# A change to a kernel

A Trainium2 kernel in raw Bass. Each change is traced through the code before it is run; then its result is given, and at the end why.

## The inputs

From the reference program:

~~~python
D_MODEL = 2048
BATCH = 1
SEQ = 512
DEPTH = 1
DEC_BATCH = 8
DEC_SEQ = 8
PAST_LEN = 4096
PAGE_SIZE = 128
D_MIX = D_MODEL
HEAD_DIM = 128
A_WIDTH = D_MIX // 2
A_HEADS = A_WIDTH // HEAD_DIM
B_WIDTH = D_MIX - A_WIDTH
B_GROUPS = B_WIDTH // HEAD_DIM
CHUNK = 128
CONV_W = 3
D_FF = ((8 * D_MODEL) // 3 + 255) // 256 * 256
IN_COLS = 2 * A_WIDTH + 3 * B_WIDTH
EPS = 1e-6
kernel_name = "hybrid_chunk_sgu_shortconv_convffn_step"
_drawn_inputs = setup_inputs
def setup_inputs(seed: int = 0) -> dict:
    key = jax.random.key(seed)
    ks = jax.random.split(key, 24)
    f32 = jnp.float32
    nrm = lambda k, s, sc=1.0: (jax.random.normal(k, s, f32) * sc)
    gain = lambda k, s: 1.0 + 0.1 * jax.random.normal(k, s, f32)
    return {
        "x_prompt": nrm(ks[0], (BATCH, SEQ, D_MODEL)),
        "x_sample": nrm(ks[1], (DEC_BATCH, DEC_SEQ, D_MODEL)),
        "state_conv_mix": nrm(ks[2], (DEPTH, DEC_BATCH, CONV_W - 1, B_WIDTH)),
        "state_conv_ffn": nrm(ks[3], (DEPTH, DEC_BATCH, CONV_W - 1, D_FF)),
        "norm_mix_g": gain(ks[4], (DEPTH, D_MODEL)),
        "w_in": nrm(ks[5], (DEPTH, D_MODEL, IN_COLS), D_MODEL ** -0.5),
        "sgu_norm_g": gain(ks[6], (DEPTH, A_WIDTH)),
        "w_s": nrm(ks[7], (DEPTH, A_HEADS, CHUNK, CHUNK), CHUNK ** -0.5),
        "b_s": gain(ks[8], (DEPTH, A_HEADS, CHUNK)),
        "conv_mix_w": nrm(ks[9], (DEPTH, CONV_W, B_WIDTH), CONV_W ** -0.5),
        "conv_mix_b": nrm(ks[10], (DEPTH, B_WIDTH), 0.01),
        "out_norm_a_g": gain(ks[11], (DEPTH, A_WIDTH)),
        "out_norm_b_g": gain(ks[12], (DEPTH, B_WIDTH)),
        "w_out": nrm(ks[13], (DEPTH, D_MIX, D_MODEL), D_MIX ** -0.5),
        "norm_ffn_g": gain(ks[14], (DEPTH, D_MODEL)),
        "w_gate": nrm(ks[15], (DEPTH, D_MODEL, D_FF), D_MODEL ** -0.5),
        "w_up": nrm(ks[16], (DEPTH, D_MODEL, D_FF), D_MODEL ** -0.5),
        "conv_ffn_w": nrm(ks[17], (DEPTH, CONV_W, D_FF), CONV_W ** -0.5),
        "conv_ffn_b": nrm(ks[18], (DEPTH, D_FF), 0.01),
        "w_down": nrm(ks[19], (DEPTH, D_FF, D_MODEL), D_FF ** -0.5),
        "final_norm_g": gain(ks[20], (D_MODEL,)),
    }
def setup_inputs(seed=0):
    import zlib
    import numpy as np
    out = dict(_drawn_inputs(seed))
    spreads = {}
    factors = {'conv_mix_b': 8.0, 'conv_ffn_b': 8.0}
    for name, (base, spread) in spreads.items():
        noise = np.random.default_rng([zlib.crc32(name.encode()), seed]).standard_normal(out[name].shape)
        drawn = base * np.exp(spread * noise) if base else spread * noise
        out[name] = __import__('jax').numpy.asarray(drawn.astype(out[name].dtype))
    for name, factor in factors.items():
        out[name] = (out[name] * factor).astype(out[name].dtype)
    return out
~~~

## The kernel

This version passes the check below. Parts that the changes do not touch are left out, as marked.

~~~python
from contextlib import ExitStack
import concourse.bass as bass
from concourse import mybir
F32 = mybir.dt.float32
F32R = mybir.dt.float32r
ALU = mybir.AluOpType
ACT = mybir.ActivationFunctionType
ds = bass.ds
P = 128
def build_layer(nc, x_prompt, x_sample, state_conv_mix, state_conv_ffn, norm_mix_g, w_in, sgu_norm_g,
                w_s, b_s, conv_mix_w, conv_mix_b, out_norm_a_g, out_norm_b_g, w_out, norm_ffn_g,
                w_gate, w_up, conv_ffn_w, conv_ffn_b, w_down, final_norm_g,
                y_prompt, y_sample, new_mix_prompt, new_ffn_prompt, new_mix_sample, new_ffn_sample,
                new_chunk_v):
    _, SEQ, DM = x_prompt.shape
    NB, NS, _ = x_sample.shape
    FF = w_gate.shape[2]
    AW = sgu_norm_g.shape[1]
    assert w_s.shape[2] == P and AW % P == 0 and conv_mix_b.shape[1] == AW and DM == 2 * AW
    SAMP = NB * NS
    T = SEQ + SAMP
    HALF = T // 2
    KT = DM // P
    HEADS = AW // P
    TB = SEQ // P
    FT = FF // P
    PK = KT // 2
    PJ = KT // 2
    STD = 4
    PAIRS = FT // 2
    VISITS = KT // 2
    CHUNKS = ((0, 3), (3, 3), (6, 4), (10, 4), (14, 4), (18, 4))
# ... lines 33 to 48 left out
    with ctx:
# ... lines 50 to 122 left out
        facc = sb("facc", [P, T], at=zpad_at)
        ident = sb("ident", [P, P])
        ones_r = sb("ones_r", [P, P], F32R)
        ones = ones_r[:, :].bitcast(F32)
        mix_rows = sb("mix_rows", [P, ROWS, HEADS])
        vecs = sb("vecs", [P, 104])
        small = sb("small", [P, 32])
# ... lines 130 to 144 left out
        SLOT = JM * 2 * HALF * 4
# ... lines 146 to 154 left out
        out_nat = sb("out_nat", [P, TB + 1, DM], at=h_at + 4 * SLOT)
# ... lines 156 to 158 left out
        rms_nat = small[:, 8:8 + TB + 1]
        eps_t = small[:, 16:17]
        blk_mask = small[0:SAMP, 24:24 + NB]
        xg_bufs = [scaled, u_gelu, rms, rb]
        fin_g = [rms, rb]
        fin_sq = [u_gelu, vn]
        G_MIX, G_FFN, G_FIN, G_SGU, G_OUT, MIX_W, MIX_B = 0, 16, 32, 48, 56, 72, 96
        ps = psum("ps", [P, 8, 512])
# ... lines 167 to 188 left out
        bank_read = sem("bank_read")
        c_filled = sem("c_filled")
        d_filled = sem("d_filled")
        d_read = sem("d_read")
# ... lines 193 to 272 left out
        fsq_ready = sem("fsq_ready")
        fg_ready = sem("fg_ready")
        facc_done = sem("facc_done")
        f_t = sem("f_t")
        f_ready = sem("f_ready")
        fssq_done = sem("fssq_done")
        frms_ready = sem("frms_ready")
        frrms_ready = sem("frrms_ready")
        out_d = sem("out_d")
        out_a = sem("out_a")
        stored = sem("stored")
        stored_sp = sem("stored_sp")
        scratch = nc.dram_tensor("xT_scratch", [P, KT * T], F32).ap()
        xp, xs = x_prompt[0], x_sample.rearrange("b s d -> (b s) d")
        zs = zpad[:, 2 + SEQ:ZP].rearrange("p (b t) -> p b t", b=NB)
        def samp8(ap):
            return ap.rearrange("p (b t) -> p b t", b=NB)
        def conv_samp(buf):
            return buf[:, SEQ:SEQ + NB * (NS + 2)].rearrange("p (b t) -> p b t", b=NB)[:, :, 2:NS + 2]
        assert CV == SEQ + NB * (NS + 2)
# ... lines 293 to 297 left out
        def visit(v):
            f0, n = CHUNKS[v // VISITS]
# ... lines 300 to 314 left out
        def act_round(r):
            return ((ue[:, 0:2, :], slice(0, 2)), (ue[:, 0:5:4, :], slice(2, 5, 2)),
                    (ue[:, 1:3, :], slice(3, 7, 3)), (ue[:, 0:1, :], slice(5, 6)))[r]
        def first_piece(i, u):
            return i * (4 * NQ) + (N0 - 4 * NQ + NQ * u)
        def banks(v):
            if v < LAST_V:
                b = 4 * (v % 2)
# ... lines 323 to 328 stand in the diff
            def load(q, c, src, first=False):
                if not first:
                    sp.wait_ge(lo_ready, q - 1)
                dst = raw[:, c % 2]
                if len(src.shape) == 3 and src.shape[2] != P:
                    dst = dst.rearrange("p (k j) c -> p k (j c)", k=4)
                sp.dma_start(dst, src).then_inc(raw_landed[c % 2], 16)
# ... lines 336 to 342 left out
            sp.dma_start(vec_nat[0:KT, :], norm_mix_g[0].rearrange("(t c) -> t c", c=P)).then_inc(gain_landed, 16)
            for tb in range(TB + 1):
                if tb < TB:
                    sp.dma_start(x_nat[tb][:, :], xp[tb * P:(tb + 1) * P, :]).then_inc(xnat_landed[tb], 16)
                else:
                    sp.dma_start(x_nat[tb][0:SAMP, :], xs).then_inc(xnat_landed[tb], 16)
# ... lines 349 to 351 left out
            with sp.Fori(1, HEADS // 2) as i:
                for s in range(2):
                    tile2(w_in, i * 2 + (HEADS + s), i * 4 + 2 * s)
            with sp.Fori(0, HEADS // 2) as i:
                for s in range(2):
                    tile2(w_in, i * 2 + s, i * 4 + (2 * HEADS + 2 * s))
            with sp.Fori(0, HEADS) as i:
                for s, part in enumerate((4, 3, 2)):
                    tile2(w_in, i + part * HEADS, i * 6 + (4 * HEADS + 2 * s))
            with sp.Fori(0, KT) as i:
# ... lines 362 to 368 left out
            def quad_loads(i, u, first=False):
                n, f = first_piece(i, u), i * 4 + u
                def part(w, e, dst, landed):
                    sp.dma_start(dst, wpart(w, f, e)).then_inc(landed, 16)
                if first:
                    sp.wait_ge(lo_ready, n - 1)
                    part(w_gate, 0, raw[:, 0], raw_landed[0])
                    sp.wait_ge(b12_read, 1)
                    part(w_up, 0, raw_c[:, :, :], c_landed)
                    part(w_up, 1, raw_d[:, :, :], d_landed)
                    sp.wait_ge(lo_ready, n)
                    part(w_gate, 1, raw[:, 1], raw_landed[1])
                else:
                    sp.wait_ge(sum_done, i * 16 + (u * 4 - 16))
                    part(w_up, 0, raw_c[:, :, :], c_landed)
                    sp.wait_ge(lo_ready, n - 2)
                    part(w_gate, 1, raw[:, 1], raw_landed[1])
                    sp.wait_ge(lo_ready, n - 1)
                    part(w_up, 1, raw_d[:, :, :], d_landed)
                    sp.wait_ge(lo_ready, n)
# ... lines 389 to 391 left out
            with sp.Fori(2, FT // 4) as i:
                for u in range(4):
                    quad_loads(i, u)
            for v in range(VISITS * len(CHUNKS)):
                f0, n, g = visit(v)
                if v == 0:
                    sp.wait_ge(stage_b_out, 16 * (PAIRS - 2))
                    sp.wait_ge(sum_done, 4 * (FT - STD) - 1)
                elif v == 1:
                    sp.wait_ge(form_landed[1], 16)
                sp.wait_ge(lo_ready, N_LAST + 4 if v == 0 else D0 if v == 1 else D0 + NQ * (v - 1))
# ... lines 403 to 419 stand in the diff
            g.memset(ident[:, :], 0.0).then_inc(consts_ready, 1)
            g.memset(mix_rows[:, :, :].rearrange("p r t -> p (r t)"), 1.0).then_inc(consts_ready, 1)
            g.memset(small[:, :], EPS).then_inc(consts_ready, 1)
            pool.wait_ge(consts_ready, 3)
            g.affine_select(out=ident[:, :], in_=ident[:, :], compare_op=ALU.not_equal, fill=1.0, base=0,
                            pattern=[[-1, P]], channel_multiplier=1).then_inc(consts_ready, 1)
# ... lines 426 to 432 left out
            rows = ((G_FFN, norm_ffn_g[0], 16), (G_FIN, final_norm_g, 16),
                    (G_SGU, sgu_norm_g[0], 8), (G_OUT, out_norm_a_g[0], 8), (G_OUT + 8, out_norm_b_g[0], 8),
                    (MIX_B, conv_mix_b[0], 8))
            for at, v, n in rows:
# ... lines 437 to 458 left out
            def square_sum(k, done, count, out=None):
# ... lines 460 to 465 left out
                g.tensor_tensor(acc[:, :], acc[:, :], psq[:, :], ALU.add).then_inc(acc_done, 1)
# ... lines 467 to 476 left out
            with pool.Fori(0, HEADS // 2) as i:
                for s in range(2):
                    pool.wait_ge(v_ready, i * 2 + (s + 1))
                    g.dma_start(vc[:, ds(i * (2 * P) + s * P, P)], v_nat[0:SAMP, s, TB, :]).then_inc(v_out[s], 16)
            def conv_pads(k, src):
                pool.wait_ge(conv_done, k)
                g.tensor_copy(zs[:, :, 0:2], src).then_inc(pads_ready, 1)
            def save_rows(k, dst, i):
                pool.wait_ge(z_ready, k + 1)
                g.tensor_copy(dst[:, 0:2, ds(i, 1)].rearrange("p r a -> p (r a)"), zpad[:, SEQ:SEQ + 2])
# ... lines 487 to 570 left out
            def add_x2(n, v):
                pool.wait_ge(bank_read, 3 * v + 3)
                g.dma_start(X[:, 2 * n:2 * n + 2, :].rearrange("p k t -> p (k t)"),
                            x2_scratch[:, 2 * n * T:(2 * n + 2) * T], accum_op=ALU.add).then_inc(x_back[n], 16)
            def sums13(v):
# ... lines 576 to 580 left out
                g.tensor_tensor(down_sum(v), down_form(v, 6), down_form(v, 5), ALU.add).then_inc(s13_ready, 1)
                g.tensor_tensor(down_form(v, 6), down_form(v, 0), down_form(v, 6), ALU.subtract).then_inc(s13_ready, 1)
            def snap_add(v, n, ready, j, half):
                pool.wait_ge(ready, v + 1)
                xt = X[:, j, half * HALF:(half + 1) * HALF]
                g.tensor_tensor(xt, xt, snaps[:, n, :], ALU.add).then_inc(snap_added, 1)
            def fin_sum(j):
                pool.wait_ge(fsq_ready, j + 1)
                pool.wait_ge(facc_done, j + 1)
                g.tensor_tensor(facc[:, :], facc[:, :], fin_sq[j % 2][:, :], ALU.add).then_inc(facc_done, 1)
# ... lines 591 to 598 left out
            for v in range(VISITS * len(CHUNKS)):
# ... lines 600 to 602 left out
                if v >= VISITS:
                    pool.wait_ge(bank_read, 3 * (v - VISITS) + 3)
# ... lines 605 to 608 left out
                if v + 1 < VISITS * len(CHUNKS):
                    sums13(v + 1)
                if v == 4:
                    pool.wait_ge(rows_staged, 1)
                    g.dma_start(new_ffn_prompt[0, 0].rearrange("r (t c) -> (r t) c", c=P), ffn_stage[0:2 * FT, 0, :]).then_inc(rows_out, 16)
                    rows = new_ffn_sample[0].rearrange("b k (t c) -> (b k t) c", c=P)
                    g.dma_start(rows[0:5 * P, :].rearrange("(n p) c -> p n c", p=P), ffn_stage[:, 1:6, :]).then_inc(rows_out, 16)
                    g.dma_start(rows[5 * P:2 * NB * FT, :], ffn_stage[0:2 * NB * FT - 5 * P, 6, :]).then_inc(rows_out, 16)
                    g.dma_start(new_mix_prompt[0, 0].rearrange("r (t c) -> (r t) c", c=P), mix_stage[0:16, 0, :]).then_inc(rows_out, 16)
                    g.dma_start(new_mix_sample[0].rearrange("b k (t c) -> (b k t) c", c=P), mix_stage[:, 1, :]).then_inc(rows_out, 16)
                if v == 5:
                    pool.wait_ge(rows_out, 5 * 16)
                    g.memset(facc[:, :], 0.0).then_inc(facc_done, 1)
# ... lines 622 to 630 left out
                elif 3 <= v <= 5:
# ... lines 632 to 634 left out
                if 1 <= ch < len(CHUNKS) - 1 and gv < 5:
                    if ch == len(CHUNKS) - 2 and gv == 0:
                        pool.wait_ge(act_stored, 16 * (3 * PAIRS + 2))
                    k = NQ * (ch + 1) + gv
                    load_form(k, piece_done, D0 + NQ * (VISITS * ch - 1) + (k - 12) % NQ + 1)
                if ch < len(CHUNKS) - 1 and gv == VISITS - 1:
                    for t in (5, 6):
                        if t == 6:
# ... lines 643 to 656 stand in the diff
            def split_hi(q, c, free=None):
                if free is not None:
                    act.wait_ge(*free)
                act.wait_ge(raw_landed[c % 2], landed(q, c))
                a.activation(w_hi[:, c % 4], raw[:, c % 2], ACT.Copy).then_inc(hi_ready, 1)
            def down_hi(m):
# ... lines 663 to 666 left out
                elif k == 1:
                    act.wait_ge(s13_ready, 2 * v + 1)
                elif k in (3, 4):
                    act.wait_ge(s24_ready, 2 * v + k - 2)
                elif k == 6:
# ... lines 672 to 675 left out
            def root(n, scale, prev):
# ... lines 677 to 679 left out
                a.activation(rms[:, 0:SEQ], ps[:, SSQ_BANK, :], ACT.Sqrt, bias=eps_t, scale=scale)
                a.activation(rms[:, SEQ:T], ssq_samp, ACT.Sqrt, bias=eps_t, scale=scale).then_inc(rms_ready, 1)
            act.wait_ge(vec_t, 1)
            a.activation(vecs[:, 0:KT], ps[:, 1, 0:KT], ACT.Copy).then_inc(vec_ready, 1)
            def x_hi(u):
                tb, kq = u // 4, u % 4
                n = P if tb < TB else SAMP
# ... lines 687 to 689 left out
            def x_square(tb):
                n = P if tb < TB else SAMP
# ... lines 692 to 695 left out
            for tb in range(TB + 1):
                n = P if tb < TB else SAMP
# ... lines 698 to 706 left out
                elif tb == 2:
# ... lines 708 to 713 left out
                elif tb == 3:
# ... lines 715 to 719 left out
            a.activation(rms_nat, ssq_nat, ACT.Sqrt, bias=eps_t, scale=1.0 / DM).then_inc(nat_ready, 1)
# ... lines 721 to 723 left out
            a.activation(rb[:, SEQ:T], ssq_samp, ACT.Copy).then_inc(rms_ready, 1)
# ... lines 725 to 755 left out
            def v_store(i, s):
                act.wait_ge(v_t, i + 1)
                a.activation(v_nat[:, s, 0:TB, :].rearrange("p b d -> p (b d)"), ps[:, T_BANK, :], ACT.Copy)
                a.activation(v_nat[0:SAMP, s, TB, :], t_samp, ACT.Copy).then_inc(v_ready, 1)
# ... lines 760 to 778 left out
            def tap2(k, w, b, prev):
# ... lines 780 to 783 left out
                a.activation(cv[:, :], zpad[:, 2:ZP], ACT.Identity, bias=b, scale=w).then_inc(tap2_done, 1)
# ... lines 785 to 828 left out
            def x2_root(half):
                act.wait_ge(ssq_done, 3 + KT + half)
                act.wait_ge(y_ready, KT)
                a.activation(rms[:, half * HALF:(half + 1) * HALF], ps[:, (SSQ_BANK, MIX_BANK)[half], 0:HALF], ACT.Sqrt,
                             bias=eps_t, scale=1.0 / DM).then_inc(rms_ready, 1)
# ... lines 834 to 854 left out
            def act_hi(j, r, first=False):
# ... lines 856 to 868 left out
                else:
                    last = isinstance(j, int) and j == PAIRS - 1
                    act.wait_ge(act_stored, j * 48 + 16 * (r + 1 - (r == 3 and not last)))
# ... lines 872 to 894 left out
            def std_quad(q):
# ... lines 896 to 909 left out
                a.activation(zs[:, :, 2:], samp8(ps[:, b + 1, SEQ - HALF:HALF]), ACT.Copy).then_inc(z_ready, 1)
# ... lines 911 to 983 left out
            for u in range(4):
                quad(FT // 4 - 1, u, last=u == 3)
# ... lines 986 to 993 left out
            def bank_snap(v, n, k, bank, done):
# ... lines 995 to 997 left out
                elif v >= 1:
                    act.wait_ge(bank_read, 3 * (v - 1) + (1, 3, 2)[n])
                a.activation(snaps[:, n, :], ps[:, bank, 0:HALF], ACT.Copy).then_inc(done, 1)
            def fill_c(v):
                gv = v % VISITS
                act.wait_ge(bank_read, 3 * (v - 2) + 3)
                if v > LAST_V:
                    act.wait_ge(d_read, v)
# ... lines 1006 to 1008 left out
            def fill_d(v):
                gv = v % VISITS
                act.wait_ge(bank_read, 3 * (v - 1) + 3 if v > LAST_V else 3 * (v - 2) + 3)
                a.activation(ps[:, banks(v)[3], 0:HALF], X[:, 2 * gv + 1, 0:HALF], ACT.Copy, scale=-1.0).then_inc(d_filled, 1)
            def take_d(v):
                act.wait_ge(piece_done, D0 + NQ * v + 6)
                a.activation(X[:, 2 * (v % VISITS) + 1, 0:HALF], ps[:, banks(v)[3], 0:HALF], ACT.Copy, scale=-1.0
                             ).then_inc(d_read, 1)
            def last_tile(j, read):
                act.wait_ge(bank_read, read)
                if j >= 2:
                    act.wait_ge(facc_done, j)
                else:
                    act.wait_ge(facc_done, 1)
                    act.wait_ge(act_stored, 16 * (3 * PAIRS + 2))
                a.activation(fin_sq[j % 2][:, :], X[:, j, :], ACT.Square).then_inc(fsq_ready, 1)
                if j >= 2:
                    act.wait_ge(f_t, j - 1)
                a.activation(fin_g[j % 2][:, :], X[:, j, :], ACT.Copy, scale=vecs[:, G_FIN + j:G_FIN + j + 1]).then_inc(fg_ready, 1)
            for v in range(VISITS * len(CHUNKS)):
# ... lines 1029 to 1036 left out
                    fill_d(v)
                down_hi(m + 4)
                bank_snap(v, 1, 1, bank_b, p5_snap)
                if v > LAST_V:
                    last_tile(2 * gv - 1, 3 * v)
                down_hi(m + 5)
                down_hi(m + 6)
# ... lines 1044 to 1049 stand in the diff
                if more:
                    down_hi(m + 7)
                    down_hi(m + 8)
                if more:
                    down_hi(m + 9)
                take_d(v)
                if v >= LAST_V:
# ... lines 1057 to 1068 stand in the diff
        def _(dve):
            v = nc.vector
            def row(buf, k):
                return buf[:, ds(k, 1), :].rearrange("p a t -> p (a t)")
            def split_lo(q, c):
                dve.wait_ge(hi_ready, q + 1)
                v.tensor_tensor(w_lo[:, c % 4], raw[:, c % 2], w_hi[:, c % 4].bitcast(F32),
# ... lines 1076 to 1082 left out
            def reciprocal_rms(n, dst):
                dve.wait_ge(rms_ready, n)
                v.reciprocal(dst[:, :], rms[:, :]).then_inc(rrms_ready, 1)
            dve.wait_ge(consts_ready, 2)
            v.tensor_copy(ones_r[:, :], mix_rows[:, :, :].rearrange("p r t -> p (r t)")[:, 0:P]).then_inc(ones_ready, 1)
            def x_lo(u):
                tb, kq = u // 4, u % 4
                n = P if tb < TB else SAMP
                at = (slice(None), slice(4 * kq, 4 * kq + 4), slice(tb * P, tb * P + n))
# ... lines 1092 to 1094 left out
            for tb in range(TB + 1):
                n = P if tb < TB else SAMP
# ... lines 1097 to 1112 left out
            for tb in range(TB - 1, TB + 1):
                n = P if tb < TB else SAMP
                v.tensor_tensor_reduce(x_nat[tb][0:n, :], x_nat[tb][0:n, :], x_nat[tb][0:n, :], 1.0, 0.0, ALU.mult, ALU.add,
                                       ssq_nat[0:n, tb:tb + 1]).then_inc(ssqd_ready, 1)
            v.tensor_copy(sel[:, :, :], ident[:, 0:NS].rearrange("p (a j) -> p a j", a=1).broadcast_to([P, NB, NS])
                          ).then_inc(sel_ready, 1)
            dve.wait_ge(nat_ready, 1)
            v.reciprocal(rms_nat, rms_nat).then_inc(rrms_ready, 1)
            dve.wait_ge(rrms_ready, 1)
            for tb in range(TB + 1):
                n = P if tb < TB else SAMP
                d = v.tensor_scalar(sq[0:n, tb * P:tb * P + n], ident[0:n, 0:n], rms_nat[0:n, tb:tb + 1], None, ALU.mult)
# ... lines 1125 to 1162 left out
            def gate_a(i):
# ... lines 1164 to 1168 left out
                v.tensor_tensor(samp8(prod[:, SEQ:T]), samp8(mix_samp),
                                bias_b[:, ds(i, 1), 0:NS].broadcast_to([P, NB, NS]), ALU.add).then_inc(mix_read, 1)
# ... lines 1171 to 1175 left out
            v.reciprocal(rv[:, :], rms[:, :]).then_inc(rrms_ready, 1)
# ... lines 1177 to 1219 left out
            def conv_taps(k, w1, w0):
                dve.wait_ge(tap2_done, k + 1)
                v.scalar_tensor_tensor(out=cv[:, :], in0=zpad[:, 1:ZP - 1], scalar=w1, in1=cv[:, :],
                                       op0=ALU.mult, op1=ALU.add).then_inc(tap1_done, 1)
                dve.wait_ge(tap1_done, k + 1)
                v.scalar_tensor_tensor(out=cv[:, :], in0=zpad[:, 0:ZP - 2], scalar=w0, in1=cv[:, :],
                                       op0=ALU.mult, op1=ALU.add).then_inc(conv_done, 1)
# ... lines 1227 to 1229 left out
            def group_b(i, first, c, last=False):
# ... lines 1231 to 1262 left out
                v.tensor_tensor(samp8(yi[:, SEQ:T]), samp8(prod[:, SEQ:T]), conv_samp(cv), ALU.mult).then_inc(y_raw, 1)
# ... lines 1264 to 1282 left out
            def w_out_tile(m, s, done=None):
# ... lines 1284 to 1286 left out
                v.tensor_tensor(xm[:, HALF:T], xm[:, HALF:T], pair(s, 1), ALU.add).then_inc(tile_read, 1)
# ... lines 1288 to 1304 left out
            v.tensor_tensor(X[:, KT - 1, 0:HALF], X[:, KT - 1, 0:HALF], pair(1, 0), ALU.add).then_inc(x2_added, 1)
            split_lo(G0 + 2, 2)
            for half in range(2):
                hs = slice(half * HALF, (half + 1) * HALF)
                dve.wait_ge(rms_ready, 3 + KT + half)
                v.reciprocal(rb[:, hs], rms[:, hs]).then_inc(rrms_ready, 1)
                if half == 0:
                    dve.wait_ge(piece_done, G0)
                    v.tensor_tensor(X[:, KT - 1, HALF:T], X[:, KT - 1, HALF:T], pair(1, 1), ALU.add).then_inc(tile_read, 1)
# ... lines 1314 to 1366 left out
            def sum1(i, u):
# ... lines 1368 to 1370 left out
                v.tensor_tensor(raw_e[:, :, :], raw_c[:, :, :], raw_d[:, :, :], ALU.add).then_inc(sum_done, 1)
# ... lines 1372 to 1445 left out
            def quad(i, u, prev=True, last=False):
# ... lines 1447 to 1469 left out
                v.tensor_tensor(zpad[:, 2:2 + HALF], ps[:, b + 2, 0:HALF], snap[:, :], ALU.add).then_inc(c11_done, 1)
# ... lines 1471 to 1475 left out
                m = SEQ - HALF
                v.tensor_tensor(zpad[:, 2 + HALF:2 + SEQ], ps[:, b + 1, 0:m], snap[:, 0:m], ALU.add)
                v.tensor_tensor(zs[:, :, 2:], samp8(ps[:, b + 1, m:HALF]), samp8(snap[:, m:HALF]),
                                ALU.add).then_inc(z_ready, 1)
                gate_conv(q)
                if last:
                    dve.wait_ge(down_landed[0], 16)
                    v.tensor_tensor(down_sum(0), down_form(0, 6), down_form(0, 5), ALU.add).then_inc(s13_ready, 1)
# ... lines 1484 to 1514 left out
            for u in range(4):
                quad(FT // 4 - 1, u, last=u == 3)
# ... lines 1517 to 1521 left out
            def add_c(vi, j):
                dve.wait_ge(piece_done, D0 + NQ * vi + 3)
                dve.wait_ge(p1_snap, vi + 1)
                v.tensor_tensor(X[:, j, 0:HALF], snaps[:, 0, :], ps[:, banks(vi)[2], 0:HALF], ALU.add).then_inc(bank_read, 1)
            def add_b(vi, j):
# ... lines 1527 to 1531 left out
                v.tensor_tensor(X[:, j, HALF:T], snaps[:, 2, :] if vi < VISITS else X[:, j, HALF:T], ps[:, banks(vi)[1], 0:HALF], ALU.add).then_inc(bank_read, 1)
            def add_a(vi, j):
                dve.wait_ge(piece_done, D0 + NQ * vi + 7)
                dve.wait_ge(d_read, vi + 1)
                v.tensor_tensor(X[:, j + 1, HALF:T], snaps[:, 1, :] if vi < VISITS else X[:, j + 1, HALF:T], ps[:, banks(vi)[0], 0:HALF], ALU.add)
                v.tensor_tensor(X[:, j + 1, 0:HALF], X[:, j + 1, 0:HALF], ps[:, banks(vi)[0], 0:HALF], ALU.add
                                ).then_inc(bank_read, 1)
            def out_store(j, s):
# ... lines 1540 to 1546 stand in the diff
                j = 2 * gv
                if vi >= 1:
                    add_a(vi - 1, 2 * ((vi - 1) % VISITS))
                    down_lo(m + 3)
                down_lo(m + 4)
                down_lo(m + 5)
                if vi > LAST_V:
                    out_store(j - 2, 0)
# ... lines 1555 to 1561 left out
                if vi > LAST_V:
                    out_store(j - 1, 1)
                if vi + 1 < NV:
                    down_lo(m + 9)
                    down_s4(vi + 1)
                if vi in LATE_ROUNDS:
                    act_lo(PAIRS - 1, LATE_ROUNDS[vi])
                    if LATE_ROUNDS[vi] == 1:
# ... lines 1570 to 1587 stand in the diff
            te = nc.tensor
            def three(out, whi, wlo, xhi, xlo, start, stop):
                te.matmul(out, whi, xhi, start=start, stop=False)
                te.matmul(out, whi, xlo, start=False, stop=False)
                return te.matmul(out, wlo, xhi, start=False, stop=stop)
            def b_tile(kk, cols, y):
                return (y01[:, kk, 0, cols], y01[:, kk, 1, cols]) if y and kk < 2 else (h_hi[:, kk, cols], h_lo[:, kk, cols])
            def gemm(q, c, p, q1=None, mid=None, q3=None, y=False, half_done=None):
                for half in range(2):
                    cols = slice(half * HALF, (half + 1) * HALF)
                    for s in range(2):
                        if half == 0:
                            pe.wait_ge(lo_ready, q + s + 1)
                        for k in range(PK):
                            kk = s * PK + k
                            last = three(pair(p, half), w_hi[:, (c + s) % 4, k, :], w_lo[:, (c + s) % 4, k, :],
                                         *b_tile(kk, cols, y), kk == 0, kk == KT - 1)
                        if half == 1:
                            last.then_inc(piece_done, 1)
                        elif s == 1 and half_done is not None:
                            last.then_inc(half_done, 1)
# ... lines 1609 to 1611 left out
            def gemm2_by_k(q, ready, after):
                for kk in range(KT):
                    s, k = kk // PK, kk % PK
                    pe.wait_ge(ready, kk + 1)
                    for tile in range(2):
# ... lines 1617 to 1621 left out
                        for half in range(2):
                            cols = slice(half * HALF, (half + 1) * HALF)
                            last = three(pair(tile, half), w_hi[:, c, k, :], w_lo[:, c, k, :],
                                         *b_tile(kk, cols, True), kk == 0, kk == KT - 1)
                        if k == PK - 1:
                            last.then_inc(piece_done, 1)
                    if kk in after:
                        after[kk]()
            def ssq(src):
                te.matmul(ps[:, SSQ_BANK, :], ones[:, :], src[:, 0:SEQ], start=True, stop=True)
                te.matmul(ssq_samp, ones[:, :], src[:, SEQ:T], start=True, stop=True).then_inc(ssq_done, 1)
            pe.wait_ge(consts_ready, 4)
            pe.wait_ge(gain_landed, 16)
            te.transpose(ps[:, 1, 0:KT], vec_nat[0:KT, :], ident[0:KT, 0:KT]).then_inc(vec_t, 1)
            def x_transposes(tb):
                n = P if tb < TB else SAMP
                pe.wait_ge(xnat_landed[tb], 16)
                for kq in range(4):
# ... lines 1640 to 1642 left out
                    for k in range(4):
                        last = te.transpose(ps[:, 4 + kq, k * n:(k + 1) * n],
                                            x_nat[tb][0:n, (4 * kq + k) * P:(4 * kq + k + 1) * P], ident[0:n, 0:n])
                    last.then_inc(x_t, 1)
            for tb in range(TB):
                x_transposes(tb)
                if tb == 2:
                    pe.wait_ge(vecs_landed, 8 * 16)
                    te.transpose(ps[:, 2, 0:104], vec_nat[0:104, :], ident[0:104, 0:104])
                    te.transpose(ps[:, 2, 128:256], mixst_nat[:, :], ident[:, :]).then_inc(vec_t, 1)
            def spread_x_ssq():
# ... lines 1654 to 1657 left out
                te.matmul(ssq_samp, ones[0:SAMP, :], sq[0:SAMP, SEQ:T], start=True, stop=True).then_inc(ssq_done, 1)
            def params_t():
# ... lines 1660 to 1663 left out
                for r in range(4 + 2 * NB):
                    b, c = (6, r) if r < 11 else (7, r - 11)
                    last = te.transpose(ps[:, b, c * FT:(c + 1) * FT], ffn_nat[:, r, :], ident[0:FT, 0:FT])
                last.then_inc(param_t, 1)
# ... lines 1668 to 1674 left out
            for half in range(2):
                cols = slice(half * HALF, (half + 1) * HALF)
                pe.wait_ge(xlo_ready, 4 * 3 if half == 0 else 4 * (TB + 1))
                for tile in range(2):
                    if half == 0 and tile == 1:
                        pe.wait_ge(vec_ready, 3)
                    for s in range(2):
# ... lines 1682 to 1684 left out
                        for k in range(PK):
                            kk = s * PK + k
                            last = three(pair(tile, half), w_hi[:, c, k, :], w_lo[:, c, k, :],
                                         h_hi[:, kk, cols], h_lo[:, kk, cols], kk == 0, kk == KT - 1)
                        if half == 1:
                            last.then_inc(piece_done, 1)
# ... lines 1691 to 1701 left out
            def v_transposes(i, first=False):
# ... lines 1703 to 1708 left out
                te.transpose(t_samp, vn[:, SEQ:T], ident[:, :]).then_inc(v_t, 1)
# ... lines 1710 to 1718 left out
            def y_ssq(n):
# ... lines 1720 to 1722 left out
                for cols, out in ((slice(0, SEQ), ps[:, SSQ_BANK, :]), (slice(SEQ, T), ssq_samp)):
                    te.matmul(out, ones_r[:, :], sq_hi[:, cols], start=True, stop=False)
                    last = te.matmul(out, ones_r[:, :], sq_lo[:, cols], start=False, stop=True)
                last.then_inc(ssq_done, 1)
# ... lines 1727 to 1773 left out
            def x2_ssq(half):
                cols = slice(half * HALF, (half + 1) * HALF)
# ... lines 1776 to 1781 left out
                te.matmul(out, ones[:, :], sq[:, cols], start=False, stop=True).then_inc(ssq_done, 1)
# ... lines 1783 to 1787 left out
            def first_quad():
                for half in range(2):
                    for s in range(2):
                        for k in range(PK):
# ... lines 1792 to 1794 left out
                            for tile in range(2):
# ... lines 1796 to 1798 left out
                                last = three(ps[:, 2 * tile + half, 0:HALF], w_hi[:, c, k, :], w_lo[:, c, k, :],
                                             hq[:, 2 * half + e, 0, j, :], hq[:, 2 * half + e, 1, j, :], kk == 0, kk == KT - 1)
                                if half == 1 and k == PK - 1:
                                    last.then_inc(piece_done, 1)
            def std_quad(q):
# ... lines 1804 to 1807 left out
                for tile, half in ((0, 1), (1, 1), (0, 0), (1, 0)) if q == STD - 1 else ((0, 0), (0, 1), (1, 0), (1, 1)):
                    for s in range(2):
# ... lines 1810 to 1812 left out
                        for k in range(PK):
                            kk = s * PK + k
                            e, j = kk % 2, kk // 2
                            last = three(ps[:, b + 2 * tile + half, 0:HALF], w_hi[:, c, k, :], w_lo[:, c, k, :],
                                         hq[:, 2 * half + e, 0, j, :], hq[:, 2 * half + e, 1, j, :], kk == 0, kk == KT - 1)
                        if half == halves[1]:
                            last.then_inc(piece_done, 1)
                        elif q == STD - 1 and tile == 1 and s == 1:
                            last.then_inc(b12_read, 1)
# ... lines 1822 to 1833 left out
            def product(i, u, t, bank, start, stop):
# ... lines 1835 to 1837 left out
                for j in range(PJ):
                    out = ps[:, bank, 0:HALF]
                    te.matmul(out, w_hi[:, c, j, :], b_form(t, 0, j), start=start and j == 0, stop=False, skip_group_check=True)
                    te.matmul(out, w_hi[:, c, j, :], b_form(t, 1, j), start=False, stop=False, skip_group_check=True)
                    last = te.matmul(out, w_lo[:, c, j, :], b_form(t, 0, j), start=False, stop=stop and j == PJ - 1,
                                     skip_group_check=True)
                last.then_inc(piece_done, 1)
# ... lines 1845 to 1872 left out
            def states_t():
# ... lines 1874 to 1876 left out
                for n in range(7):
                    at, m = (0, 2 * FT) if n == 0 else (2 * FT + (n - 1) * P, min(P, 2 * NB * FT - (n - 1) * P))
                    te.transpose(ps[0:m, 4 + n // 4, (n % 4) * P:(n % 4 + 1) * P], flat[:, at:at + m], ident[:, :])
                te.transpose(ps[0:16, 6, 0:P], mix_rows[:, 0:2, :].rearrange("p r t -> p (r t)"), ident[:, :])
                te.transpose(ps[:, 6, P:2 * P], mix_rows[:, 2:, :].rearrange("p r t -> p (r t)"),
                             ident[:, :]).then_inc(rows_t, 1)
            def down_product(vi, k, bank, start, stop):
# ... lines 1884 to 1891 left out
                for j in range(n):
                    te.matmul(out, dw_hi[:, m % 4, j, :], act_f[:, j, 0, :], start=start and j == 0, stop=False, skip_group_check=True)
                    te.matmul(out, dw_hi[:, m % 4, j, :], act_f[:, j, 1, :], start=False, stop=False, skip_group_check=True)
                    last = te.matmul(out, dw_lo[:, m % 4, j, :], act_f[:, j, 0, :], start=False, stop=stop and j == n - 1,
                                     skip_group_check=True)
                last.then_inc(piece_done, 1)
            def out_t(j):
                s = j % 2
                pe.wait_ge(fg_ready, j + 1)
                if j >= 2:
                    pe.wait_ge(f_ready, j - 1)
                else:
# ... lines 1904 to 1910 stand in the diff
                if vi == 3:
                    pe.wait_ge(rows_staged, 1)
                if vi > LAST_V:
                    pe.wait_ge(bank_read, 3 * vi - 2)
                elif vi >= 2:
                    pe.wait_ge(bank_read, 3 * (vi - 1))
                down_product(vi, 0, ba, True, False)
                if vi > LAST_V:
                    pe.wait_ge(bank_read, 3 * vi - 1)
# ... lines 1920 to 1927 left out
                if vi == 2:
                    pe.wait_ge(bank_read, 6)
                    states_t()
                pe.wait_ge(p5_snap, vi + 1)
                down_product(vi, 4, bb, False, True)
                if vi > LAST_V:
                    out_t(j - 1)
                if vi >= VISITS:
                    pe.wait_ge(d_filled, vi - VISITS + 1)
                down_product(vi, 5, bd, vi < VISITS, True)
# ... lines 1938 to 1949 stand in the diff
_OUTS = [(1, 512, 2048), (8, 8, 2048), (1, 1, 2, 1024), (1, 1, 2, 5632), (1, 8, 2, 1024), (1, 8, 2, 5632),
         (1, 8, 8, 1024)]
def kernel(**inputs):
    import numpy as _np
    import concourse.bacc as _bacc
    from concourse import mybir as _mybir
# ... lines 1956 to 1962 left out
    for i, shape in enumerate(_OUTS):
# ... lines 1964 to 1967 left out
~~~

## The check

Each version is built for the chip and then run in the instruction-level simulator with its race detector on. The run must end, and the outputs must be finite and agree with the reference within bounds. A version can fail by a data race, a semaphore race, a deadlock, NaN or inf, wrong values, a read of memory that it has not written, or a refusal by the build. The simulator fills memory that was never written with NaN and refuses most reads of bytes that still belong to an earlier tile.

## Change 1, to the kernel above

~~~diff
--- before.py
+++ after.py
@@ -323,6 +323,9 @@
                 return b, b + 1, b + 2, b + 3
             a, c, d = ((0, 2, 3), (2, 3, 0), (3, 0, 2))[(v - LAST_V) % 3]
             return a, 1, c, d
+        LOW, HIGH = slice(0, AW), slice(AW, DM)
+        OUT_D = ((0, slice(0, AW // 2)), (0, slice(AW // 2, AW)), (0, HIGH), (TB, LOW), (2, HIGH))
+        OUT_A = ((1, LOW), (2, LOW), (3, LOW), (1, HIGH), (3, HIGH))
         block = ctx.enter_context(nc.Block())
         @block.sync
         def _(sp):
@@ -403,17 +406,18 @@
                 sp.dma_start(down_buf(v)[:, 0:n].rearrange("p j e n c -> p (j e) (n c)"),
                              w_down[0][2 * f0 * P:2 * (f0 + n) * P, g * 2 * P:(g + 1) * 2 * P].rearrange(
                                  "(k p) c -> p k c", p=P)).then_inc(down_landed[v % 2], 16)
-            for n in range(2):
-                sp.wait_ge(out_a, n + 1)
-                cols = slice(n * AW, (n + 1) * AW)
-                sp.dma_start(y_prompt[0][P:2 * P, cols], out_nat[:, 1, cols]).then_inc(stored_sp, 16)
-            sp.wait_ge(out_a, 3)
-            sp.dma_start(y_prompt[0][3 * P:4 * P, :], out_nat[:, 3, :]).then_inc(stored_sp, 16)
+            samples = y_sample.rearrange("b s d -> (b s) d")
+            for n, (tb, cols) in enumerate(OUT_D):
+                sp.wait_ge(out_d, n + 1)
+                if tb < TB:
+                    sp.dma_start(y_prompt[0][tb * P:(tb + 1) * P, cols], out_nat[:, tb, cols]).then_inc(stored_sp, 16)
+                else:
+                    sp.dma_start(samples[:, 0:AW], out_nat[0:SAMP, TB, 0:AW]).then_inc(stored_sp, 16)
             sp.wait_ge(rows_out, 5 * 16)
             sp.wait_ge(v_out[0], 16 * HEADS // 2)
             sp.wait_ge(v_out[1], 16 * HEADS // 2)
-            sp.wait_ge(stored_sp, 3 * 16)
-            sp.wait_ge(stored, 4 * 16)
+            sp.wait_ge(stored_sp, 16 * len(OUT_D))
+            sp.wait_ge(stored, 16 * (len(OUT_A) + 1))
         @block.gpsimd
         def _(pool):
             g = nc.gpsimd
@@ -643,14 +647,12 @@
                             pool.wait_ge(down_landed[(v + 2) % 2], 16 * ((v + 2) // 2 + 1))
                         load_form(NQ * (ch + 1) + t, piece_done, D0 + NQ * v + t - 4)
             fin_sum(KT - 2)
-            for n in range(2):
-                pool.wait_ge(out_d, n + 1)
-                cols = slice(n * AW, (n + 1) * AW)
-                g.dma_start(y_prompt[0][0:P, cols], out_nat[:, 0, cols]).then_inc(stored, 16)
-            pool.wait_ge(out_d, 3)
-            g.dma_start(y_sample.rearrange("b s d -> (b s) d"), out_nat[0:SAMP, TB, :]).then_inc(stored, 16)
-            pool.wait_ge(out_d, 4)
-            g.dma_start(y_prompt[0][2 * P:3 * P, :], out_nat[:, 2, :]).then_inc(stored, 16)
+            for n, (tb, cols) in enumerate(OUT_A):
+                pool.wait_ge(out_a, n + 1)
+                g.dma_start(y_prompt[0][tb * P:(tb + 1) * P, cols], out_nat[:, tb, cols]).then_inc(stored, 16)
+                if n == 1:
+                    pool.wait_ge(out_d, 4)
+                    g.dma_start(y_sample.rearrange("b s d -> (b s) d")[:, AW:DM], out_nat[SAMP:P, TB, 0:AW]).then_inc(stored, 16)
         @block.scalar
         def _(act):
             a = nc.scalar
@@ -1044,6 +1046,8 @@
                 bank_snap(v, 2, 3, bank_a, u2_snap)
                 if v == 2:
                     rows_stage()
+                elif v == 3:
+                    a.activation(small[:, 17:18], eps_t, ACT.Sqrt)
                 if v in LATE_ROUNDS:
                     act_hi(PAIRS - 1, LATE_ROUNDS[v])
                 more = v + 1 < VISITS * len(CHUNKS)
@@ -1057,12 +1061,17 @@
                     last_tile(2 * gv, 3 * v + 2)
             last_tile(KT - 1, 3 * VISITS * len(CHUNKS))
             act.wait_ge(fssq_done, 1)
-            a.activation(rms_nat[:, 0:TB], ps[:, 0, 0:TB], ACT.Sqrt, bias=eps_t, scale=1.0 / DM)
-            a.activation(rms_nat[0:SAMP, TB:TB + 1], ps[0:SAMP, 0, TB:TB + 1], ACT.Sqrt, bias=eps_t[0:SAMP],
-                         scale=1.0 / DM).then_inc(frms_ready, 1)
+            a.activation(rms_nat[:, 0:TB], ps[:, 0, 0:TB], ACT.Sqrt, bias=eps_t, scale=1.0 / DM).then_inc(frms_ready, 1)
+            act.wait_ge(fssq_done, 2)
+            for rows, c in ((slice(0, SAMP), TB), (slice(SAMP, P), TB + 1)):
+                a.activation(rms_nat[rows, TB:TB + 1], ps[rows, 0, c:c + 1], ACT.Sqrt, bias=eps_t[rows],
+                             scale=1.0 / DM).then_inc(frms_ready, 1)
             act.wait_ge(frrms_ready, 1)
-            act.wait_ge(f_ready, KT)
-            for tb, cols in ((1, slice(0, AW)), (1, slice(AW, DM)), (3, slice(0, DM))):
+            for n, (tb, cols) in enumerate(OUT_A):
+                if n == 0:
+                    act.wait_ge(f_ready, KT // 2)
+                elif n == 3:
+                    act.wait_ge(f_ready, KT)
                 a.activation(out_nat[:, tb, cols], out_nat[:, tb, cols], ACT.Copy,
                              scale=rms_nat[:, tb:tb + 1]).then_inc(out_a, 1)
         @block.vector
@@ -1540,7 +1549,9 @@
                 dve.wait_ge(f_t, j + 1)
                 v.tensor_copy(out_nat[:, 0:TB, j * P:(j + 1) * P],
                               ps[:, 4 + 2 * s, :].rearrange("p (b c) -> p b c", b=TB))
-                v.tensor_copy(out_nat[0:SAMP, TB, j * P:(j + 1) * P], ps[0:SAMP, 5 + 2 * s, 0:P]).then_inc(f_ready, 1)
+                rows = slice(0, SAMP) if j < KT // 2 else slice(SAMP, P)
+                c = j % (KT // 2) * P
+                v.tensor_copy(out_nat[rows, TB, c:c + P], ps[rows, 5 + 2 * s, 0:P]).then_inc(f_ready, 1)
             NV = VISITS * len(CHUNKS)
             for vi in range(NV):
                 gv, m = vi % VISITS, NQ * vi
@@ -1570,18 +1581,20 @@
                         act_t4(PAIRS - 1)
             add_a(NV - 1, KT - 2)
             out_store(14, 0)
-            dve.wait_ge(fsq_ready, KT)
-            dve.wait_ge(facc_done, KT)
-            v.tensor_tensor(facc[:, :], facc[:, :], fin_sq[(KT - 1) % 2][:, :], ALU.add).then_inc(facc_done, 1)
-            out_store(15, 1)
             dve.wait_ge(frms_ready, 1)
-            v.reciprocal(rms_nat[:, 0:TB], rms_nat[:, 0:TB])
-            v.reciprocal(rms_nat[0:SAMP, TB:TB + 1], rms_nat[0:SAMP, TB:TB + 1]).then_inc(frrms_ready, 1)
+            v.reciprocal(rms_nat[:, 0:TB], rms_nat[:, 0:TB]).then_inc(frrms_ready, 1)
             dve.wait_ge(frrms_ready, 1)
-            dve.wait_ge(f_ready, KT)
-            for tb, cols in ((0, slice(0, AW)), (0, slice(AW, DM)), (TB, slice(0, DM)), (2, slice(0, DM))):
-                n = P if tb < TB else SAMP
-                v.tensor_scalar(out_nat[0:n, tb, cols], out_nat[0:n, tb, cols], rms_nat[0:n, tb:tb + 1], None,
+            for n, (tb, cols) in enumerate(OUT_D):
+                if n == 0:
+                    dve.wait_ge(f_ready, KT // 2)
+                elif n == 2:
+                    out_store(15, 1)
+                    dve.wait_ge(f_ready, KT)
+                elif n == 3:
+                    dve.wait_ge(frms_ready, 3)
+                    v.reciprocal(rms_nat[:, TB:TB + 1], rms_nat[:, TB:TB + 1]).then_inc(frrms_ready, 1)
+                    dve.wait_ge(frrms_ready, 2)
+                v.tensor_scalar(out_nat[:, tb, cols], out_nat[:, tb, cols], rms_nat[:, tb:tb + 1], None,
                                 ALU.mult).then_inc(out_d, 1)
         @block.tensor
         def _(pe):
@@ -1904,7 +1917,10 @@
                     pe.wait_ge(bank_read, 3 * LAST_V)
                 for b in range(TB):
                     te.transpose(ps[:, 4 + 2 * s, b * P:(b + 1) * P], fin_g[s][:, b * P:(b + 1) * P], ident[:, :])
-                te.transpose(ps[0:SAMP, 5 + 2 * s, 0:P], fin_g[s][:, SEQ:T], ident[:, :]).then_inc(f_t, 1)
+                if j < KT // 2:
+                    te.transpose(ps[0:SAMP, 5 + 2 * s, 0:P], fin_g[s][:, SEQ:T], ident[:, :]).then_inc(f_t, 1)
+                else:
+                    te.transpose(ps[:, 5 + 2 * s, 0:P], fin_g[s][:, T - P:T], ident[:, :]).then_inc(f_t, 1)
             for vi in range(VISITS * len(CHUNKS)):
                 ba, bb, bc, bd = banks(vi)
                 j = 2 * (vi % VISITS)
@@ -1938,12 +1954,17 @@
                 pe.wait_ge(u2_snap, vi + 1)
                 down_product(vi, 6, ba, False, True)
             out_t(14)
+            def final_ssq(src, start, stop):
+                for c, t0, n in [(tb, tb * P, P) for tb in range(TB)] + [(TB, SEQ, SAMP), (TB + 1, T - P, P)]:
+                    mm = te.matmul(ps[0:n, 0, c:c + 1], src[:, t0:t0 + n], ones[:, 0:1], start=start, stop=stop, skip_group_check=True)
+                    if stop and c in (TB - 1, TB + 1):
+                        mm.then_inc(fssq_done, 1)
+            pe.wait_ge(facc_done, KT)
+            pe.wait_ge(d_read, VISITS * len(CHUNKS))
+            final_ssq(facc, True, False)
+            pe.wait_ge(fsq_ready, KT)
+            final_ssq(fin_sq[(KT - 1) % 2], False, True)
             out_t(15)
-            pe.wait_ge(facc_done, KT + 1)
-            for tb in range(TB + 1):
-                n = P if tb < TB else SAMP
-                last = te.matmul(ps[0:n, 0, tb:tb + 1], facc[:, tb * P:tb * P + n], ones[:, 0:1], start=True, stop=True)
-            last.then_inc(fssq_done, 1)
 _INS = ["x_prompt", "x_sample", "state_conv_mix", "state_conv_ffn", "norm_mix_g", "w_in", "sgu_norm_g", "w_s",
         "b_s", "conv_mix_w", "conv_mix_b", "out_norm_a_g", "out_norm_b_g", "w_out", "norm_ffn_g", "w_gate",
         "w_up", "conv_ffn_w", "conv_ffn_b", "w_down", "final_norm_g"]
~~~

### Trace

1. The diff in order.
 - New names `LOW`, `HIGH`, `OUT_D` (5 entries) and `OUT_A` (5 entries).
 - The sync queue stores the `OUT_D` pieces on `stored_sp`, and the final waits change.
 - The gpsimd queue stores the `OUT_A` pieces plus the high half of the sample rows, on `stored`.
 - Scalar: a dummy Sqrt into `small[:, 17:18]` at v == 3; three root activations on `frms_ready`; `OUT_A` scaling.
 - Vector `out_store`: for j >= 8 the sample rows go to partitions 64..127 of `out_nat[:, TB]`, columns 0..1023.
 - Vector tail: the last add into `facc` is removed; reciprocals are split, with `OUT_D` scaling.
 - Tensor `out_t`: a 128-column transpose for j >= 8.
 - Tensor tail: `final_ssq` runs twice over PSUM bank 0, columns 0..5, and `fssq_done` is raised twice.

2. Sizes: SEQ 512, SAMP 64, T 576, TB 4, KT 16, AW 1024, DM 2048, 48 visits. `OUT_D` covers tile 0 low in two quarters, tile 0 high, the samples and tile 2 high. `OUT_A` covers 1 low, 2 low, 3 low, 1 high, 3 high. Together they cover tiles 0 to 3 over all columns exactly once, with the samples separate.

3. Do the stores cover the samples? Sync stores `out_nat[0:SAMP, TB, 0:AW]` to `samples[:, 0:AW]` after `out_d` reaches 4. Gpsimd stores `out_nat[SAMP:P, TB, 0:AW]` to `[:, AW:DM]`, also after `pool.wait_ge(out_d, 4)`. The fourth `OUT_D` item is `(TB, LOW)`, which scales all 128 partitions. Final waits: `stored_sp` gets 5 x 16 and `stored` gets (5 + 1) x 16, both equal to what is raised. Each wait takes the full total, so partial DMA completions cannot satisfy it early.

4. Is the sample layout right? For j = 8, `fin_g[s][:, T - P:T]` holds tokens 448..575, and the transpose puts tokens 512..575 on partitions 64..127. The copy `ps[rows, 5 + 2 * s, 0:P]` with rows 64..127 writes `out_nat` columns 0..127, and j = 15 writes 896..1023. For j = 7 the old rows 0..63 get columns 896..1023. The input has 128 partitions and 128 columns, and the output fits bank 5 or 7, so shapes are legal. The root for partitions 64..127 reads column `TB + 1`, whose matmul uses tokens 448..575, so the same token lands on the same partition.

5. The dummy Sqrt: `small[:, 17:18]` lies outside `rms_nat` (8..12), `eps_t` (16) and `blk_mask` (24..31). Its input was set by the memset of `small` to `EPS`, and no printed line reads column 17. This is harmless.

6. Can the tail deadlock? PE runs `out_t(14)`, then waits `facc_done` 16. The memset at v == 5 gives 1, and `fin_sum` for j = 0..14 gives 15 more, so 16 arrives without the removed Vector add. `d_read` 48 comes from `take_d(47)`. `fsq_ready` 16 comes from `last_tile(15)`, which needs `bank_read` 144 (the last `add_a`) and `facc_done` 15. Then `out_t(15)` needs `fg_ready` 16 and `f_ready` 14. Vector reaches `out_store(15, 1)` only after `frms_ready` 1, which follows `fssq_done` 1, raised before `out_t(15)` on PE. No cycle appears.

7. Scaling order. ACT items 0 to 2 touch LOW columns after `f_ready` 8, while `out_store(15)` writes columns 1920..2047. Items 3 and 4 wait for `f_ready` 16. Vector does its own high part after `f_ready` 16. The TB reciprocal waits `frms_ready` 3, so both ACT pieces have landed, and `frrms_ready` 2 precedes the read. `rms_nat[:, 0:TB]` is read by both engines after `frrms_ready` 1. These are ordered.

8. Is bank 0 free for `final_ssq`? `LAST_V` stands in an unseen line. The waits for `d_read` 48 and `facc_done` 16 appear meant to release bank 0 from its last role as `banks(47)[3]`, and that matches the rotation if `LAST_V` is 40. The value itself cannot be confirmed.

9. Now the accumulation. The first call is `final_ssq(facc, True, False)`, and each of its six matmuls has `start=start`, i.e. True, into `ps[0:n, 0, c:c + 1]`. All six share bank 0. The Trainium skill's PSUM page states that a first matmul clears the written bits of the whole 2 KiB bank over the quadrants it writes, and sets bits only at its own columns.
 - c = 0: bits cleared on all quadrants, column 0 set.
 - c = 1: column 0 cleared, column 1 set.
 - c = 3: only column 3 set.
 - c = 4: n = 64, so quadrants 0 and 1 are cleared and column 4 is set there; column 3 survives on quadrants 2 and 3.
 - c = 5: n = 128, so all are cleared and only column 5 stays set.

10. The second call is `final_ssq(fin_sq[(KT - 1) % 2], False, True)`, with start False everywhere. Columns 0..4 have clear bits, so each matmul overwrites the `facc` sum with the squares of tile 15 alone. Only column 5 accumulates. Does anything set the bits between the calls? Only `pe.wait_ge(fsq_ready, KT)` stands there, so no. `skip_group_check=True` asks for the group check to be skipped, so no refusal by that check is shown.

11. Size of the effect: the roots for all prompt tokens, and for the low half of the samples, use one tile's 128 channels out of 2048 with `scale=1.0 / DM`. The mean square is about 1/16 of the true one, so `rms_nat` is about four times too small and `y_prompt` about four times too large. The values remain finite, because 128 squares plus eps are positive. The old tail had one group per column from a completed `facc`, so no open group crossed another's start.

12. A second suspicion in the same lines: `if stop and c in (TB - 1, TB + 1)` raises `fssq_done` after column 3, while matmuls for columns 4 and 5 of bank 0 still follow on PE. ACT passes `act.wait_ge(fssq_done, 1)` and reads `ps[:, 0, 0:TB]`. The bytes differ, but the same PSUM page warns that a TensorE write and a ScalarE read of one bank and quadrant collide even on disjoint columns. No line orders those two matmuls against that read. Whether they meet depends on timing, since the two matmuls are single-column and short. It is a real bank-conflict exposure.

13. Weighing: the lost partial sums of steps 9 and 10 occur on every schedule. The bank overlap of step 12 is possible and depends on how bank conflicts are judged for disjoint bytes. Store counts, layout and waits hold up. The forecast is finite but wrong outputs, most clearly `y_prompt`, with a bank conflict as the next likeliest first report.

Verdict before the run: it gives wrong values (chance of passing: 8 in 100).

### Result

The version failed with a data race.

~~~text
PsumBankConflict: PSUM bank conflict (core 0): Activation READ(ps) and the earlier PE WRITE(ps) both use PSUM bank 0, partitions 0-31, and nothing orders them: the earlier instruction is PE instruction #16923 and engine Activation is only synchronized with PE instructions through #16921.
Prior Instruction I-18714 :  PE Matmult out=[dt.float32@ps_set+5:[[4096, 128], [1, 1]]] in=[dt.float32@ones_r_88_set:[[128, 128], [1, 1]], dt.float32@vn_75_set+448:[[576, 128], [1, 128]]] start_tensor_calc=False stop_tensor_calc=True tile_size=(128, 128) tile_position=(0, 0)  update:S[fssq_done]++1
Current Instruction I-4926 : ACT Activation wait:S[fssq_done]>=1 out=[dt.float32@small_91_set+8:[[32, 128], [1, 4]]] in=[dt.float32@ps_set:[[4096, 128], [1, 4]], dt.float32@small_91_set+16:[[32, 128], [1, 1]], 0.00048828125, 0] func=ActivationFunctionType.Sqrt  update:S[frms_ready]++1
~~~

## Trying a fix

Step 12 found this fault: Activation waits `fssq_done` 1, raised by PE #16921, while PE #16923 writes column 5 of bank 0. Steps 9 and 10's lost sums remain behind it. This repair signals after column `TB + 1` and clears bits once, at column 0.

~~~diff
--- before.py
+++ after.py
@@ -1063,5 +1063,4 @@
             act.wait_ge(fssq_done, 1)
             a.activation(rms_nat[:, 0:TB], ps[:, 0, 0:TB], ACT.Sqrt, bias=eps_t, scale=1.0 / DM).then_inc(frms_ready, 1)
-            act.wait_ge(fssq_done, 2)
             for rows, c in ((slice(0, SAMP), TB), (slice(SAMP, P), TB + 1)):
                 a.activation(rms_nat[rows, TB:TB + 1], ps[rows, 0, c:c + 1], ACT.Sqrt, bias=eps_t[rows],
@@ -1957,6 +1956,6 @@
             def final_ssq(src, start, stop):
                 for c, t0, n in [(tb, tb * P, P) for tb in range(TB)] + [(TB, SEQ, SAMP), (TB + 1, T - P, P)]:
-                    mm = te.matmul(ps[0:n, 0, c:c + 1], src[:, t0:t0 + n], ones[:, 0:1], start=start, stop=stop, skip_group_check=True)
-                    if stop and c in (TB - 1, TB + 1):
+                    mm = te.matmul(ps[0:n, 0, c:c + 1], src[:, t0:t0 + n], ones[:, 0:1], start=start and c == 0, stop=stop, skip_group_check=True)
+                    if stop and c == TB + 1:
                         mm.then_inc(fssq_done, 1)
             pe.wait_ge(facc_done, KT)
~~~

The last matmul into bank 0 now raises `fssq_done`, so every root reads a quiet bank. Column 0 clears all four quadrants; columns 1 to 5 then overwrite on the `facc` pass and accumulate on the `fin_sq` pass. One increment meets the one remaining wait, and `frms_ready` still reaches 3. The remaining risk is a fault that the conflict hid, perhaps in the half-tile sample stores or a left-out line; a pass is likely. Chance of passing: 88 in 100.

The patched version passed the check.

The passing run confirms that the two hunks together suffice; no run tested `start and c == 0` alone, and the patched version was not run on a chip. It cures the fault: every bank 0 write of `final_ssq` now precedes the roots. It gives up the prompt roots' start ahead of columns 4 and 5. Issuing column 5 first, with the start, then column 4 and the prompt columns, with the one increment after the last, would be another place to mend; a start at column 4, of 64 partitions, would clear only two quadrants.

## Why change 1 failed

The rule that decides the case is stated by the message and by the Trainium skill's PSUM page: two engines on one bank and quadrant must be ordered, even at disjoint columns. Before the change, the only `fssq_done` increment came after the last matmul, so no later write of this tail was left open.

On a chip, same-cycle access raises an error and can return wrong data. Whether these short matmuls really overlap the read is not run.

The trace in hindsight. Step 12 found the exact pair and the missing order, but then said "Whether they meet depends on timing". Step 13 used that to rank the wrong sums first. That assumed the detector needs an actual overlap. Step 13's doubt over disjoint bytes was already answered by the page that step 12 cites. The check names a race detector, and the message reports the bank conflict on the ground that nothing orders the two accesses. The ACT read also comes before any output can be compared, so the conflict is met first.

The fault of steps 9 to 11 is sound by the PSUM page. The failing run stopped before showing it, so its effect on the outputs is not run. The patched version does not have it: its one start, at column 0, comes before every sum of the tail. The other counts recheck: 16 for `facc_done`, 48 for `d_read`, 144 for `bank_read`.

To carry over. When a completion increment is moved to an earlier matmul of a series, list the later matmuls and compare their PSUM bank and quadrants, not their columns, with what the released engine reads or writes. Such an unordered pair is reported whatever the timing, ahead of a wrong value seen only in the outputs.
